# A change to a kernel

A Trainium2 kernel in raw Bass. Each change is traced through the code before it is run; then its result is given, and at the end why.

## The inputs

From the reference program:

~~~python
D_MODEL = 1024
BATCH = 1
SEQ = 256
DEPTH = 2
GRID_W = 64
CTX_LEN = 256
N_MIXERS = 2
N_MAMBA = (DEPTH + 1) // 2
N_HYENA = DEPTH // 2
DEEPNORM_ALPHA = (2 * DEPTH) ** 0.25
DEEPNORM_BETA = (8 * DEPTH) ** -0.25
LN_EPS = 1e-5
RMS_EPS = 1e-5
SSM_INNER = 2 * D_MODEL
SSM_HEAD_DIM = 64
SSM_HEADS = SSM_INNER // SSM_HEAD_DIM
SSM_GROUPS = 4
SSM_STATE = 128
SSM_CHUNK = 128
SSM_CONV = 3
SSM_CONV_DIM = SSM_INNER + 2 * SSM_GROUPS * SSM_STATE
SSM_IN_DIM = SSM_INNER + SSM_CONV_DIM + 2 * SSM_HEADS
HYENA_ORDER = 2
HYENA_SHORT = 3
HYENA_EMB = 33
HYENA_FF = 64
HYENA_INNER_MLPS = 2
HYENA_STEEP_DECAY = 0.3
HYENA_GENTLE_DECAY = 1.5
HYENA_TARGET = 1e-2
HYENA_NORM_EPS = 1e-6
PEER_HEADS = 8
PEER_NKEYS = 128
PEER_EXPERTS = PEER_NKEYS * PEER_NKEYS
PEER_DK = 256
PEER_TOPK = 16
PEER_BLOCK = 128
kernel_name = 'hybrid_ssd_hyena_peer_dit'
~~~

## The kernel

This version passes the check below. Parts that the changes do not touch are left out, as marked.

~~~python
import math
from contextlib import ExitStack
import concourse.bass as bass
from concourse import mybir
F32 = mybir.dt.float32
F32R = mybir.dt.float32r
U32 = mybir.dt.uint32
ACT = mybir.ActivationFunctionType
ALU = mybir.AluOpType
AX = mybir.AxisListType
P = 128
D = 1024
KD = D // P
T = 256
TT = T // P
GRID_W = 64
ROWS = T // GRID_W
# ... lines 18 to 20 left out
INNER = 2 * D
HEADS = 32
HD = 64
GROUPS = 4
HPG = HEADS // GROUPS
GW = HPG * HD
XBC_CT = (INNER + 2 * GROUPS * P) // P
# ... lines 28 to 44 stand in the diff
MASKED = 2.0 ** 100
TINY = 2.0 ** -120
WEIGH_FIRST = (16, 18, 20, 23)
ORDER = 2
HY_EPS = 1e-6
HY_FF = 64
HY_EMB = 33
PH = 8
NK = 128
TOPK = 16
HALVED = 5
BY_TILE = (2, 3)
NROW = 2 * PH
LAST_DOTS = 1
# ... lines 59 to 65 stand in the diff
HYENA_STAGED = (1, 2, 2, 3, 4, 5, 6, 7, 9, 10, 11, 11)
HELD_ROWS = 22
# ... lines 68 to 76 left out
V_CW, V_CB, V_NW = 0, 216, 240
V_HCW, V_HCB, V_HB, V_C, V_AB = 256, 328, 352, 368, 384
# ... lines 79 to 82 left out
C_ID, C_LE, C_GE, C_LT, C_GT, C_ONE, C_IOTA = range(7)
# ... lines 84 to 93 left out
    def use(self, key, bank):
        assert key not in self.where, key
        self.where[key] = (bank, self.count[bank], 0)
        self.count[bank] += 1
    def loop(self, rounds, uses):
        per = [sum(b == bank for _, b in uses) for bank in range(8)]
# ... lines 100 to 107 left out
        bank, base, per = self.where[key]
# ... lines 109 to 121 left out
        self.sem, self.n = sem, 0
# ... lines 123 to 126 left out
def build_program(nc, A, out):
    ctx = ExitStack()
    with ctx:
        build_in(nc, A, out, ctx)
def build_in(nc, A, out, ctx):
    sems = {}
    def sem(name):
        if name not in sems:
            sems[name] = ctx.enter_context(nc.semaphore(name))
# ... lines 136 to 153 stand in the diff
    banks = ctx.enter_context(nc.psum_tensor("bank", [P, 8, 512], F32))
    ps = [banks[:, b, :] for b in range(8)]
    ident = cst[:, C_ID, :]
    with ExitStack() as s:
        sums_later = sb(s, "sum_rows_later", [P, 4, 2 * T], F32R)
    with ExitStack() as s:
        hT = sb(s, "mixer_input_T", [P, KD, 2 * T])
        bcT = sb(s, "BC_T", [P, 8, T])
        work = sb(s, "conv_work_or_state2", [P, 4096])
        btok = sb(s, "B_tokens", [P, 4, GROUPS * P])
        dtb = sb(s, "dt_bias", [2 * HEADS, 1])
        aneg = sb(s, "a_log_rows", [P, 2 * HEADS])
        dskip = sb(s, "d_skip_rows", [P, HEADS])
        dt_t = sb(s, "dt", [P, 4, 2 * HEADS])
        a_t = sb(s, "a", [P, 4, 2 * HEADS])
# ... lines 169 to 175 stand in the diff
                hThi = sb(q, "mixer_input_T_hi", [P, KD, 2 * T], F32R)
                hTlo = sb(q, "mixer_input_T_lo", [P, KD, 2 * T], F32R)
                whi = [sb(q, f"weights_hi{j}", [P, KD, P], F32R) for j in range(2)]
                wlo = [sb(q, f"weights_lo{j}", [P, KD, P], F32R) for j in range(2)]
            with ExitStack() as q:
# ... lines 181 to 183 left out
                xw = [sb(q, f"x_weighted{j}", [P, INNER]) for j in range(2)]
                S1 = sb(q, "state_ctx", [P, 2, INNER])
        with ExitStack() as x:
            sb(x, "first_x_tokens", [P, 2, INNER])
            dtw_split = sb(x, "dt_weights_split", [P, KD, P], F32R)
        with ExitStack() as x:
            sb(x, "first_x_tokens_", [P, 2, INNER])
            out_w = [sb(x, f"out_weights{j}", [P, 2, D]) for j in range(2)]
            uT = sb(x, "output_input_T", [P, TT, INNER // P, P])
            out_w += [sb(x, f"out_weights{j}", [P, 2, D]) for j in range(2, 6)]
# ... lines 194 to 200 stand in the diff
    EM = [EM0, [btok[:, 2 * d:2 * d + 2, :].rearrange("p a b -> p (a b)").rearrange("p (h b) -> p h b", h=HPG) for d in range(2)]]
    cbm = hT[:, 6:8, 0:P]
# ... lines 203 to 206 left out
    step_floor, log_steps = (hT[:, 6 + j, 0:P] for j in range(2))
    one_or_pair = hT[:, 7, P:2 * P]
# ... lines 209 to 218 stand in the diff
    xc = [work[:, 3072 + j * 512:3072 + (j + 1) * 512] for j in range(2)]
    fv = hT[0:HY_FF, 4, 0:8]
    fw1 = hT[0:HY_EMB, 4, 64:128]
    fw2 = hT[0:HY_FF, 4, 128:256].rearrange("p (j b) -> p j b", j=2)
    feat = hT[0:HY_EMB, 5, 0:T]
    hid = hT[0:HY_FF, 0:4, 0:T]
# ... lines 225 to 230 stand in the diff
        prod = sb(s, "dot_products", [P, D])
        dg = [sb(s, f"weight_diagonal{j}", [P, P]) for j in range(DIAG)]
# ... lines 233 to 281 left out
        last = sb(s, f"hyena_weight_block{HYENA_RING - 1}", [P, 2048])
# ... lines 283 to 297 left out
    plan = BankPlan()
    full = [sem(f"bank{b}_full") for b in range(8)]
    read = [sem(f"bank{b}_read") for b in range(8)]
    def plan_peer(l):
# ... lines 302 to 334 left out
        if l == 0:
            for m in range(PIECES):
                for t in range(TT):
                    for side in range(2):
                        plan.use(("hflt", m, t, side), 4 + side)
# ... lines 340 to 356 stand in the diff
    plan.use("sums", 5)
# ... lines 358 to 414 left out
    weight_ring = Ring(wring, [sem(f"weight_block{s}_loaded") for s in range(RING)])
    query_rings = [Ring([w], [sem(f"query_block{b}_loaded")]) for b, w in ((4, late_scores), (5, fc), (6, silu_and_products))]
    hyena_ring = Ring(hring, [sem(f"hyena_weight_block{s}_loaded") for s in range(HYENA_RING)])
    def columns(name, b):
        return A[name][b].rearrange("p (k c) -> p k c", k=KD)
# ... lines 420 to 430 stand in the diff
    def stage(name, b0, aps, done, ring=weight_ring):
        for n, ap in enumerate(aps):
# ... lines 433 to 457 stand in the diff
    stage_ada(1, len(CONV_DOTS) // 2, FRONT_DOTS // 2)
# ... lines 459 to 466 left out
    staged = FRONT_DOTS // 2
    for i, b in enumerate(HYENA_BLOCKS):
        stage("hin", b, [columns("h_in_blocks", b)], lambda n: by_bank(("hu", n)), hyena_ring)
        stage_ada(1, staged, FRONT_DOTS // 2 + HYENA_STAGED[i], hyena_ring)
        staged = FRONT_DOTS // 2 + HYENA_STAGED[i]
# ... lines 472 to 482 left out
    def wait_read(eng, key, i=0):
        b, n = plan(key, i)
        eng.wait_ge(read[b], n + 1)
    def wait_full(eng, key, i=0):
        b, n = plan(key, i)
        eng.wait_ge(full[b], n + 1)
        return b
# ... lines 490 to 492 left out
        before = l * ((UNITS - 1 - slot) // UVR + 1)
# ... lines 494 to 505 left out
    def half_block(name, q):
        ring, n = place[name, q // 2]
        w = ring.buffers[ring.slot(n)[0]]
        return w[:, :].rearrange("p (k c) -> p k c", k=KD)[:, :, (q % 2) * P:(q % 2 + 1) * P]
    def block_in(eng, at):
        ring, n = at
        slot, loaded = ring.slot(n)
        eng.wait_ge(ring.loaded[slot], loaded)
        return ring.buffers[slot]
    def conv_tile(q):
        return CONV_TILES[q]
    def conv_tap(q, i, j):
        c = V_CW + (3 * i + j) * 24 + conv_tile(q)
        return vec[:, c:c + 1]
# ... lines 520 to 530 stand in the diff
                    sp.wait_ge(*ring.done[n - len(ring.buffers)])
                slot = ring.slot(n)[0]
                k = ring.blocks[n].shape[1]
                dst = ring.buffers[slot][:, :].rearrange("p (k c) -> p k c", k=k)
                sp.dma_start(dst, ring.blocks[n]).then_inc(ring.loaded[slot], 16)
        def at(*key):
            return place[key][1]
        def ln_rows(l, j):
            sp.wait_ge(sem("norms_applied"), TT * (2 * l + j))
            sp.dma_start(lnb[:, 0, :], A["ln_g"][l, j].partition_broadcast(P)).then_inc(sem("ln_rows_in"), 16)
            sp.dma_start(lnb[:, 1, :], A["ln_b"][l, j].partition_broadcast(P)).then_inc(sem("ln_rows_in"), 16)
        def ln_row(l):
# ... lines 543 to 569 stand in the diff
            (fv[:, 2:3], A["h_f_b2"][0, 1:2, :].rearrange("o f -> f o")), (fv[:, 3:4], A["h_freq"].rearrange("o f -> f o")),
            (fw1, A["h_f_w1"][0]), (fw2, A["h_f_w2"][0].rearrange("j a b -> a j b")), (feat, A["filter_features"]),
        ]:
            sp.dma_start(dst, src).then_inc(sem("filter_network_in"), 16)
# ... lines 574 to 580 stand in the diff
        wait_full(sp, ("S2", 1, GROUPS - 1))
        for b in (4, 5):
            sp.dma_start(out_w[b], rows("m_out_blocks", b)).then_inc(sem(f"out_weights{b}_in"), 16)
        wait_full(sp, ("yoff", 1, GROUPS - 1, 1))
        for b in (6, 7):
            sp.dma_start(out_w[b], rows("m_out_blocks", b)).then_inc(sem(f"out_weights{b}_in"), 16)
        weights(at("z", 1), at("z", 2) + 1)
        sp.wait_ge(sem("scan_mixed"), 1)
        for b in range(OUT_BLOCKS):
            if b < 4:
                sp.dma_start(out_w[b], rows("m_out_blocks", b)).then_inc(sem(f"out_weights{b}_in"), 16)
            if b + 3 < 8:
                weights(at("z", b + 2) + 1, at("z", b + 3) + 1)
        sp.dma_start(xres[:], A["x"].rearrange("o (t p) d -> p (o t) d", p=P)).then_inc(sem("x_in"), 16)
# ... lines 595 to 597 left out
        def keys(l):
            sp.dma_start(kT[:, :, :], A["p_keys_T"][l].rearrange("p (r k) -> p r k", r=NROW)).then_inc(sem("keys_in"), 16)
# ... lines 600 to 612 left out
        for h in range(2):
            src = columns("wq_blocks0", HALVED)
# ... lines 615 to 654 left out
        for ring in query_rings[1:]:
# ... lines 656 to 664 left out
    def _(pe):
        mm = nc.tensor.matmul
        def begin(key, i=0):
            b, n = plan(key, i)
            pe.wait_ge(read[b], n)
            return b
# ... lines 671 to 679 left out
        def gate_rows(l, j):
            pe.wait_ge(sem("gate_diagonals"), 2 * l + j + 1)
            diagonals = gdiag[:, :] if l else diagonal0[j]
            for h in range(2):
# ... lines 684 to 734 stand in the diff
            for n, terms in enumerate([
# ... lines 736 to 749 left out
        def conv_transposes(r):
            if r in CONV_WITH_CTX:
                n = CONV_WITH_CTX.index(r)
                pe.wait_ge(sem("conv_silu"), r + 1)
                b = begin(("xT", n))
# ... lines 755 to 780 stand in the diff
                j = 3 * d + n
# ... lines 782 to 1198 left out
    def _(pool):
# ... lines 1200 to 1204 left out
        def peer(l):
            for s_ in range(PSTEPS):
                for k in range(TOPK):
# ... lines 1208 to 1221 left out
                    pool.indirect_dma_start(uv[slot][:, :], None, A[f"p_uv{l}"],
                                            bass.IndirectOffsetOnAxis(ap=chosen[:, s_, k:k + 1], axis=0)).then_inc(uv_loaded[slot], 16)
# ... lines 1224 to 1233 stand in the diff
        peer(1)
    @block.scalar
    def _(act):
        f = nc.scalar.activation
# ... lines 1238 to 1284 stand in the diff
            act.wait_ge(sem("scan_rows_in"), 32)
            f(aneg[:], aneg[:], ACT.Exp)
# ... lines 1287 to 1289 left out
            f(dtw[:, 1, :], dtw[:, 1, :], ACT.Exp, scale=-1.0).then_inc(sem("dt_exp"), 1)
        def quad_rows():
            act.wait_ge(sem("scan_constants_in"), 32)
# ... lines 1293 to 1301 stand in the diff
                act.wait_ge(sem("dt_plus_one"), 1)
                f(dtw[:, 3, :], dtw[:, 2, :], ACT.Ln).then_inc(sem("dt_log"), 1)
            elif q == 13:
                b = wait_full(act, "decay")
                f(minus_sums.rearrange("p a h -> p (a h)"), ps[b][:, DC_IF2 * HEADS:(DC_IB3 + 1) * HEADS], ACT.Copy, scale=-1.0)
                f(dec[:, :, :].rearrange("p a b -> p (a b)"), ps[b][:, 0:12 * HEADS], ACT.Exp).then_inc(read[b], 1)
            elif q == 12:
# ... lines 1309 to 1311 left out
                f(a_twice, a_t[:, 2:4, :].rearrange("p c (d h) -> p (c d) h", d=2).unsqueeze(2).to_broadcast([P, 4, 2, HEADS]), ACT.Copy).then_inc(sem("a_twice"), 1)
            elif q == 16:
                copy_out("sums", sums, lambda b: b[0:2 * HEADS, :])
            elif q == XBC_CT:
                f(sums_hi, sums, ACT.Copy).then_inc(sem("sums_hi"), 1)
# ... lines 1317 to 1319 left out
            if q < XBC_CT:
                ct = conv_tile(q)
                c0 = 0 if q in CONV_WITH_CTX else T
                b = wait_full(act, ("xbc", q))
                if q >= 3:
# ... lines 1325 to 1332 stand in the diff
                dst = btok[:, :, (ct - INNER // P) * P:(ct - INNER // P + 1) * P] if ct >= INNER // P else xtok[:, :, ct * P:(ct + 1) * P]
                copy_out(("xT", n), dst, lambda b: b[:, :].rearrange("p (t c) -> p t c", t=4))
            r = q - 2
            if r >= 0:
                wait_read(act, ("xbc", r))
                ct = conv_tile(r)
# ... lines 1339 to 1384 left out
        def normed(g):
            for j in (2 * g, 2 * g + 1):
                b = wait_full(act, ("uT", j))
                for c in range(2):
                    ct = 2 * j + c
                    last = f(uT[:, :, ct, :], ps[b][:, c * T:(c + 1) * T].rearrange("p (t n) -> p t n", t=TT), ACT.Identity,
                             scale=vec[:, V_NW + ct:V_NW + ct + 1])
                last.then_inc(read[b], 1)
        for j in range(8):
# ... lines 1394 to 1396 left out
            if j % 2:
                act.wait_ge(sem("y_gated"), j + 1)
                for t in range(TT):
# ... lines 1400 to 1402 left out
                    f(lnt[:, t, :], yv[:, t, (j // 2) * GW:(j // 2 + 1) * GW], ACT.Square,
                      accum_out=ss[:, n:n + 1]).then_inc(sem("squares_summed"), 1)
# ... lines 1405 to 1569 left out
        def hyena_block(i):
            n = HYENA_BLOCKS[i]
            b = wait_full(act, ("hu", n))
            for c in range(2):
                ct = 2 * n + c
                f(hyena_u(ct), ps[b][:, c * T:(c + 1) * T], ACT.Identity, scale=vec[:, V_HCW + 24 + ct:V_HCW + 24 + ct + 1],
                  bias=vec[:, V_HCB + ct:V_HCB + ct + 1])
# ... lines 1577 to 1600 left out
    def _(dve):
        step = Chain(sem("vector_steps"))
        V = nc.vector
        tt, ts, stt = V.tensor_tensor, V.tensor_scalar, V.scalar_tensor_tensor
        def after(n):
            dve.wait_ge(step.sem, n)
# ... lines 1607 to 1618 stand in the diff
            elif (l, b) == (1, HELD_ROWS):
                dve.wait_ge(sem("held_rows_in"), 32)
# ... lines 1621 to 1634 stand in the diff
            o = V_AB + l * ADA_TILES + part * KD
            after(step(stt(ada[l][:, part, :], ada[l][:, part, :], 1.0 if part in (1, 4) else 0.0, vec[:, o:o + KD], ALU.add, ALU.add)))
        def fold_gain(l, pair):
            o = KD * (2 * l + pair - 1)
            shift, scale = ada[l][:, 3 * pair, :], ada[l][:, 3 * pair + 1, :]
# ... lines 1640 to 1642 left out
        def gate_diagonal(l, j):
            dve.wait_ge(sem("modulation_rows_used"), ada_dots_done[0])
            diagonals = gdiag[:, :] if l else diagonal0[j]
            if l and j:
                wait_full(dve, ("gate", 1, 0, 1))
            tt(diagonals.rearrange("p (k c) -> p k c", k=KD), ident.unsqueeze(1).to_broadcast([P, KD, P]),
               ada[l][:, GATES[j], :].unsqueeze(2).to_broadcast([P, KD, P]), ALU.mult).then_inc(sem("gate_diagonals"), 1)
        def modulate_tile(key, dsts, l, pair, t, banks_=(0, 1)):
            for j in banks_:
# ... lines 1652 to 1656 left out
                last.then_inc(read[b], 1)
# ... lines 1658 to 1661 left out
        def sine_argument(j):
            b = wait_full(dve, ("hid", j))
            ts(hid[:, 1, :], ps[b][0:HY_FF, 0:T], fv[:, j:j + 1], fv[:, 3:4], ALU.add, ALU.mult).then_inc(read[b], 1)
# ... lines 1665 to 1672 left out
            after(n)
# ... lines 1674 to 1711 stand in the diff
            b = wait_full(dve, "dt")
            V.tensor_copy(dtw[:, 0, :], ps[b][:, 0:256]).then_inc(read[b], 1)
        def step_plus_one():
            dve.wait_ge(sem("dt_exp"), 1)
            ts(dtw[:, 2, :], dtw[:, 1, :], 1.0, None, ALU.add).then_inc(sem("dt_plus_one"), 1)
# ... lines 1717 to 1736 left out
            dve.wait_ge(sem("mixer_input_lo"), KD)
# ... lines 1738 to 1755 left out
        def weigh(j):
# ... lines 1757 to 1765 left out
            tt(weighed[j % 3].rearrange("p (h d) -> p h d", h=HEADS), xtok[:, c, :].rearrange("p (h d) -> p h d", h=HEADS),
               bc(wst[:, j, :], HEADS, HD), ALU.mult).then_inc(sem("x_weighted"), 1)
# ... lines 1768 to 1774 left out
        def grid_tap(q, i, j):
# ... lines 1776 to 1778 left out
            r0, r1, c0, c1 = max(0, -di), ROWS - max(0, di), max(0, -dj), GRID_W - max(0, dj)
# ... lines 1780 to 1783 left out
            if (i, j) == (2, 2):
                last.then_inc(read[b], 1)
# ... lines 1786 to 1792 stand in the diff
            elif q == 14:
# ... lines 1794 to 2321 left out
        for part in (3, 4):
# ... lines 2323 to 2342 left out
    fi, c0 = im.copy(), re[:, :P].copy()
# ... lines 2344 to 2390 left out
def channel_columns(np, given):
    def columns(a):
        return a.reshape(-1, P)
    return np.ascontiguousarray(np.concatenate([columns(given[n]) for n in (
        "m_conv_w", "m_conv_b", "m_norm_w", "h_conv_w", "h_conv_b", "h_bias", "c", "c_ctx", "ada_b", "lag_times", "ln_g", "ln_b")]).T)
def column_blocks(np, w):
    return np.ascontiguousarray(w.reshape(KD, P, -1, BLK).transpose(2, 1, 0, 3)).reshape(-1, P, KD * BLK)
def row_blocks(np, w):
    return np.ascontiguousarray(w.reshape(-1, 2, P, w.shape[1]).transpose(0, 2, 1, 3)).reshape(-1, P, 2 * w.shape[1])
INPUTS = ["x", "c", "ctx", "c_ctx", "ada_w", "ada_b", "ln_g", "ln_b", "m_w_in", "m_conv_w", "m_conv_b", "m_a_log",
          "m_dt_bias", "m_d", "m_norm_w", "m_w_out", "h_w_in", "h_conv_w", "h_conv_b", "h_f_w1", "h_f_b1", "h_f_w2",
          "h_f_b2", "h_f_w3", "h_freq", "h_bias", "h_w_out", "p_wq", "p_k1", "p_k2", "p_u", "p_v"]
def kernel(**inputs):
# ... lines 2404 to 2408 left out
    given = {n: np.ascontiguousarray(inputs[n]) for n in INPUTS} | shape_constants(np)
    given["channel_vectors"] = channel_columns(np, given)
    tokens = np.concatenate([given.pop("ctx")[0], given["x"][0]], axis=0)
    given["tokens_T"] = np.ascontiguousarray(tokens.reshape(2 * T, KD, P).transpose(2, 1, 0)).reshape(P, KD * 2 * T)
    w = given["m_w_in"][0][:, INNER + XBC_CT * P:]
    given["dt_weights"] = np.ascontiguousarray(w.reshape(KD, P, 2 * HEADS).transpose(1, 0, 2)).reshape(P, KD * 2 * HEADS)
# ... lines 2415 to 2422 stand in the diff
    given["h_out_blocks"] = row_blocks(np, given["h_w_out"][0])
# ... lines 2424 to 2430 stand in the diff
        given[f"p_uv{l}"] = np.concatenate([u[l], v[l]], axis=1)
    keys = np.concatenate([given.pop("p_k1"), given.pop("p_k2")], axis=1)
    given["p_keys_T"] = np.ascontiguousarray(keys.transpose(0, 3, 1, 2)).reshape(DEPTH, P, NROW * NK)
    for name, a in given.items():
        arrays[f"in_{name}"] = a
        aps[name] = nc.dram_tensor(f"in_{name}", a.shape, mybir.dt.from_np(a.dtype), kind="ExternalInput").ap()
# ... lines 2437 to 2440 left out
~~~

## The check

Each version is built for the chip and then run in the instruction-level simulator with its race detector on. The run must end, and the outputs must be finite and agree with the reference within bounds. A version can fail by a data race, a semaphore race, a deadlock, NaN or inf, wrong values, a read of memory that it has not written, or a refusal by the build. The simulator fills memory that was never written with NaN and refuses most reads of bytes that still belong to an earlier tile.

## Change 1, to the kernel above

~~~diff
--- before.py
+++ after.py
@@ -28,17 +28,18 @@
 CTX_CT = XBC_CT - GROUPS
 GATES = (2, 5)
 PARTS = 6
-ADA_FIRST = (KD + 2, 0)
-FRONT_PARTS = 3
+ADA_FIRST = (2 * KD, 0)
 ADA_TILES = PARTS * KD
-FRONT_ROWS = 3
+FRONT_TILES = 4
+COL = 32
 Z_DOTS = (2,) * 8
 CONV_TILES = (16, 17, 18, 19, 0, 1, 2, 3, 4, 5, 6, 7, 20, 21, 8, 9, 10, 11, 12, 13, 14, 15, 22, 23)
 CONV_WITH_CTX = tuple(q for q, ct in enumerate(CONV_TILES) if ct < CTX_CT)
 OUT_BLOCKS = INNER // P // 2
 CONV_DOTS = tuple((1, m, q) for m, q in enumerate((1, 1, 2, 3, 4, 5, 6, 7, 13, 14, 15, 16, 17, 18)))
 FRONT_DOTS = len(CONV_DOTS) + KD
-HELD_GATE_ROWS = (FRONT_ROWS, FRONT_ROWS + 1)
+HELD_GATE_ROWS = (0, 1)
+SPLITS = 4
 DEFERRED = 2
 SCAN_DOTS = KD - 4
 BIG = 1.0e30
@@ -59,7 +60,7 @@
 BLK = 256
 RING = 4
 HYENA_RING = 5
-LO_BY_VECTOR = 2
+LO_BY_VECTOR = FRONT_TILES
 EARLY_BLOCKS = 2
 HYENA_BLOCKS = (8, 9, 10, 11, 0, 1, 2, 3, 4, 5, 6, 7)
 HYENA_DOTS = (2, 2, 2, 2, 3, 1, 2, 2, 3, 3, 0, 0)
@@ -136,18 +137,22 @@
         return sems[name]
     def sb(scope, name, shape, dt=F32):
         return scope.enter_context(nc.sbuf_tensor(name, shape, dt))
+    def weight_pair(j):
+        with ExitStack() as s:
+            return [sb(s, f"weights_{part}{j}", [P, KD, P], F32R)[:, :, :] for part in ("hi", "lo")]
+    split_pairs = [weight_pair(2)]
     spare_row = sb(ctx, "expert_rows_spare", [P, 2 * D])
     cst = sb(ctx, "constants", [P, 7, P])
     vec = sb(ctx, "channel_vectors", [P, V_COLS])
     xres = sb(ctx, "x_residual", [P, TT, D])
     wring = [sb(ctx, f"weight_block{s}", [P, 2048]) for s in range(RING)]
     lnb = sb(ctx, "ln_gain_bias", [P, 2, D])
+    split_pairs.append(weight_pair(3))
     gate = [sb(ctx, f"gate{j}", [P, D]) for j in range(2)]
-    s_col = sb(ctx, "silu_c_columns", [P, KD, 2])
     silu_and_products = sb(ctx, "silu_c_row_and_products", [P, 2 * D])
     s_row, dotj = (silu_and_products[:, j * D:(j + 1) * D] for j in range(2))
     ada = [sb(ctx, f"modulation_columns{l}", [P, PARTS, KD]) for l in range(DEPTH)]
-    ada_c = sb(ctx, "context_modulation_columns", [P, 2, KD])
+    front_mod = sb(ctx, "front_modulation", [P, KD, 2, 2])
     lnt = sb(ctx, "layer_norm_tmp", [P, 2, 512])
     small = sb(ctx, "layer_norm_small", [P, TT, 24])
     folded = sb(ctx, "folded_bias", [P, KD])
@@ -169,7 +174,7 @@
         dec = sb(s, "decays", [P, 12, HEADS])
         wst = sb(s, "state_weights", [P, 6, HEADS])
         ss = sb(s, "rms", [P, 24])
-        sb(s, "mixer_gap", [P, 64])
+        two_idents = sb(s, "two_identities", [P, 2 * HEADS])
         with ExitStack() as x:
             xtok = sb(x, "x_tokens", [P, 4, INNER])
             with ExitStack() as q:
@@ -194,7 +199,7 @@
     out_w = [bcT[:, :, :].rearrange("p a b -> p (a b)").rearrange("p (k c) -> p k c", k=2),
              btok[:, :, :].rearrange("p a b -> p (a b)").rearrange("p (k c) -> p k c", k=2)] + [w[:, :, :] for w in out_w]
     wdt = xtok[:, 1, 0:KD * 2 * HEADS].rearrange("p (k c) -> p k c", k=KD)
-    dtrow = xtok[0:2 * HEADS, 1, KD * 2 * HEADS:KD * 2 * HEADS + 2 * T]
+    dtrow = xtok[:, 1, KD * 2 * HEADS:KD * 2 * HEADS + 2 * T]
     dthi, dtlo = (dtw_split[:, :, c:c + 2 * HEADS] for c in (0, 2 * HEADS))
     dtw = lnb[:, :, :].rearrange("p a b -> p (a b)")[:, 0:1536].rearrange("p (n c) -> p n c", n=6)
     weighed = [lnb[:, :, :].rearrange("p a b -> p (a b)"), xw[0][:, :], xw[1][:, :]]
@@ -209,10 +214,12 @@
     a_twice = lnt[:, 0, 0:2 * P].rearrange("p (n s h) -> p n s h", n=4, s=2)
     sums, sums_rest = lnt[0:2 * HEADS, 0, :], lnt[:, 1, :]
     sums_hi = EM0[0][0:2 * HEADS, 0:4, :].rearrange("p a b -> p (a b)").bitcast(F32R)
-    front_rows = [w.rearrange("p (m c) -> p m c", m=2) for w in (xw[0][:, :], xw[1][:, :], xtok[:, 3, :])]
     ones_row = lnt[0:1, 0, 0:P]
-    front_parts = [gate[p // 2][0:2, (p % 2) * 512:(p % 2) * 512 + (512, 512, 256)[p]] for p in range(FRONT_PARTS)]
-    c_rows = [s_row[:, :], work[:, 3072:4096]]
+    s_col = lnt[:, 1, 0:KD * COL].rearrange("p (k c) -> p k c", k=KD)
+    front_sums = [lnt[:, j, 256:512] for j in range(2)]
+    front_bias = ss[:, 0:2 * KD].rearrange("p (n k) -> p n k", n=2)
+    group_sum = ss[:, 2 * KD:2 * KD + 2]
+    whi, wlo = zip(*((whi[j][:, :, :], wlo[j][:, :, :]) for j in range(2)), *split_pairs)
     zs = [work[:, j * 512:(j + 1) * 512] for j in range(2)]
     diagonal0 = [work[:, (1 + j) * D:(2 + j) * D] for j in range(2)]
     cacc = [work[:, j * 1024 + 512:j * 1024 + 1024] for j in range(3)]
@@ -225,6 +232,9 @@
     S2 = work[:, :].rearrange("p (a b) -> p a b", a=2)
     yv = xtok[:, 0:2, :]
     gate.append(sb(ctx, "gate2", [P, D]))
+    c_row = gate[2][0:1, :]
+    front_rows = [wring[2][:, :], wring[3][:, :], xres[:, :, :].rearrange("p a b -> p (a b)"), lnb[:, :, :].rearrange("p a b -> p (a b)"),
+                  bcT[:, :, :].rearrange("p a b -> p (a b)"), btok[:, :, :].rearrange("p a b -> p (a b)"), work[:, 0:2048], work[:, 2048:4096]]
     with ExitStack() as s:
         tT = sb(s, "t_T", [P, KD, T])
         qT = [sb(s, f"q_T{j}", [P, 2, T]) for j in range(2)]
@@ -340,17 +350,15 @@
                 plan.use(("hnorm", m), 4)
                 for i in range(5):
                     plan.use(("hspec", m, i), 5 - i % 2)
-    for row in range(2):
-        for h in range(2):
-            plan.use(("c_row", row, h), 4 + 2 * row + h)
-    for p in range(FRONT_PARTS):
-        plan.use(("ada0", p), 1 + p)
-    for n in range(2):
-        plan.use(("ada0_columns", n), 4 + n)
-    plan.use("dt_rows", 5)
-    plan.use("dt", 4)
-    for ct in range(XBC_CT):
-        plan.use(("xbc", ct), ct % 4)
+    for h in range(2):
+        plan.use(("c_row", h), 6 + h)
+    for k in range(KD):
+        plan.use(("front_sums", k), 4 + k % 2)
+        plan.use(("front_columns", k), 6 + k % 2)
+    plan.use("dt_rows", 7)
+    plan.use("dt", 7)
+    for q in range(XBC_CT):
+        plan.use(("xbc", q), q if q < FRONT_TILES + 2 else (q - FRONT_TILES - 2) % 4)
     for n in range(CTX_CT):
         plan.use(("xT", n), 6 + n % 2)
     plan.use("decay", 4)
@@ -420,11 +428,6 @@
     def rows(name, b):
         return A[name][b].rearrange("p (k c) -> p k c", k=2)
     place = {}
-    w_used = sem("weight_blocks_used")
-    used = [0]
-    def by_count():
-        used[0] += 1
-        return w_used, used[0]
     def by_bank(key):
         b, n = plan(key)
         return full[b], n + 1
@@ -433,25 +436,25 @@
             place[name, b0 + n] = ring.add(ap, done(b0 + n))
     def lo_made(q):
         return (sem("first_weights_lo"), q + 1) if q < LO_BY_VECTOR else (sem("weights_lo"), q + 1 - LO_BY_VECTOR)
-    ada_dots = [4 * FRONT_ROWS]
+    ada_dots = [0]
     def stage_ada(l, b0, b1, ring=weight_ring):
         for b in range(b0, b1):
             ada_dots[0] += 2
             place[f"ada{l}_rows", b] = ring.add(rows(f"ada_rows{l}", b), (sem("modulation_rows_used"), ada_dots[0]))
-    stage("ada0", 0, [A["ada_shift"][n].rearrange("p (k c) -> p k c", k=4) for n in range(4)] + [columns("ada_scale", 0)],
-          lambda n: by_bank(("ada0", n // 2)) if n in (1, 3, 4) else by_count())
     for n in range(XBC_CT // 2):
         stage("xbc", n, [columns("m_in_blocks", INNER // BLK + CONV_TILES[2 * n] // 2)], lambda n: lo_made(2 * n + 1))
+        if n == 1:
+            stage("front", 0, [columns("ada_front", k) for k in range(2)], lambda k: by_bank(("front_sums", k)))
         if 1 <= n < 5:
             stage_ada(1, n - 1, n)
         if 6 <= n < 9:
             stage_ada(1, n - 2, n - 1)
-    stage_ada(0, FRONT_ROWS + 2, FRONT_ROWS + 4)
+    stage_ada(0, 2, 4)
     ada_dots[0] += 4
-    staged = FRONT_ROWS + 4
+    staged = 4
     for b in range(8):
         stage("z", b, [columns("m_in_blocks", b)], lambda n: by_bank(("z", n)))
-        upto = FRONT_ROWS + 4 + sum(Z_DOTS[:b + 1]) // 2
+        upto = 4 + sum(Z_DOTS[:b + 1]) // 2
         stage_ada(0, staged, upto)
         staged = upto
     stage_ada(0, staged, staged + 4)
@@ -520,11 +523,9 @@
     block = ctx.enter_context(nc.Block())
     @block.sync
     def _(sp):
-        for row, name in enumerate(("c", "c_ctx")):
-            src = A["c"] if row == 0 else A["c_ctx"].unsqueeze(0)
-            sp.dma_start(lnb[0:1, row, :], src).then_inc(sem(f"c_row{row}_in"), 16)
-            if row == 0:
-                sp.dma_start(vec[:], A["channel_vectors"]).then_inc(sem("vectors_in"), 16)
+        sp.dma_start(vec[:], A["channel_vectors"]).then_inc(sem("vectors_in"), 16)
+        sp.dma_start(c_row, A["c"]).then_inc(sem("c_row_in"), 16)
+        sp.dma_start(cst[:, C_ID, :], A["constants"][:, 0:P]).then_inc(sem("identity_in"), 16)
         def weights(n0, n1, ring=weight_ring):
             for n in range(n0, n1):
                 if n >= len(ring.buffers):
@@ -543,27 +544,21 @@
             sp.wait_ge(sem("norms_applied"), TT * (2 * l + 1))
             sp.dma_start(lnb[0:1, 0, :], A["ln_g"][l, 1:2, :]).then_inc(sem("ln_row_in"), 16)
             sp.dma_start(lnb[0:1, 1, :], A["ln_b"][l, 1:2, :]).then_inc(sem("ln_row_in"), 16)
-        def front(b):
-            sp.dma_start(front_rows[b], rows("ada_rows0", b)).then_inc(sem(f"front_rows{b}_in"), 16)
-        def tokens(n):
-            k = slice(2 * n, 2 * n + 2)
-            sp.dma_start(hT[:, k, :], A["tokens_T"].rearrange("p (k t) -> p k t", k=KD)[:, k, :]).then_inc(sem(f"tokens{n}_in"), 16)
-        front(0)
-        sp.dma_start(cst[:, C_ID, :], A["constants"][:, 0:P]).then_inc(sem("identity_in"), 16)
-        weights(0, 2)
-        front(1)
-        weights(2, 4)
-        front(2)
-        weights(4, 6)
-        for n in range(4):
-            tokens(n)
+        for k in range(KD):
+            if k < 2:
+                weights(at("front", k), at("front", k) + 1)
+            else:
+                sp.dma_start(front_rows[k], A["ada_front"][k]).then_inc(sem(f"front_rows{k}_in"), 16)
+            sp.dma_start(hT[:, k, :], A["tokens_T"][:, k * 2 * T:(k + 1) * 2 * T]).then_inc(sem(f"tokens{k}_in"), 16)
+            if k < FRONT_TILES // 2:
+                weights(at("xbc", k), at("xbc", k) + 1)
         sp.dma_start(wdt, A["dt_weights"].rearrange("p (k c) -> p k c", k=KD)).then_inc(sem("dt_weights_in"), 16)
         sp.dma_start(dtb[:], A["m_dt_bias"].rearrange("o a b -> (a b) o")).then_inc(sem("dt_in"), 16)
-        weights(6, 7)
+        weights(4, 7)
         sp.dma_start(cst[:, 1:7, :], A["constants"][:, P:7 * P].rearrange("p (a b) -> p a b", a=6)).then_inc(sem("constants_in"), 16)
         sp.dma_start(aneg[:], A["m_a_log"].rearrange("o a b -> (o a b)").partition_broadcast(P)).then_inc(sem("scan_rows_in"), 16)
         sp.dma_start(dskip[:], A["m_d"].rearrange("o b -> (o b)").partition_broadcast(P)).then_inc(sem("scan_rows_in"), 16)
-        weights(7, at("ada0_rows", FRONT_ROWS + 2))
+        weights(7, at("ada0_rows", 2))
         sp.wait_ge(sem("mixer_input_lo"), KD)
         for dst, src in [
             (fv[:, 0:1], A["h_f_b1"].rearrange("o f -> f o")), (fv[:, 1:2], A["h_f_b2"][0, 0:1, :].rearrange("o f -> f o")),
@@ -574,7 +569,7 @@
         sp.dma_start(one_or_pair, A["scan_constants"][:, 0:P]).then_inc(sem("scan_constants_in"), 16)
         sp.dma_start(sums_rest[2 * HEADS:P, :], A["scan_constants"][2 * HEADS:P, P:]).then_inc(sem("scan_constants_in"), 16)
         sp.dma_start(xres[:], rows("ada_rows0", HELD_GATE_ROWS[1])).then_inc(sem("held_gate_rows1_in"), 16)
-        weights(at("ada0_rows", FRONT_ROWS + 2), at("z", 0))
+        weights(at("ada0_rows", 2), at("z", 0))
         sp.wait_ge(sem("x_weighted_first_used"), 2)
         sp.dma_start(lnb[:], rows("ada_rows0", HELD_GATE_ROWS[0])).then_inc(sem("held_gate_rows0_in"), 16)
         weights(at("z", 0), at("z", 1))
@@ -684,51 +679,68 @@
                 b = begin(("gate", l, j, h))
                 mm(ps[b][:, :], cst[:, C_ONE, :], diagonals[:, h * 512:(h + 1) * 512], start=True, stop=True).then_inc(full[b], 1)
         pe.wait_ge(sem("ones_row_set"), 1)
-        for row in range(2):
-            pe.wait_ge(sem("silu_c_rows"), row + 1)
-            for h in range(2):
-                b = begin(("c_row", row, h))
-                mm(ps[b][:, :], ones_row, lnb[0:1, row, h * 512:(h + 1) * 512], start=True, stop=True).then_inc(full[b], 1)
-        def front_columns(p):
-            wait_read(pe, ("ada0", p))
-            n = p // 2
-            b = begin(("ada0_columns", n)) if p % 2 == 0 else plan(("ada0_columns", n))[0]
-            for j in range(front_parts[p].shape[1] // P):
-                o = 2 * (4 * (p % 2) + j)
-                last = nc.tensor.transpose(ps[b][:, o:o + 2], front_parts[p][:, j * P:(j + 1) * P], ident[0:2, 0:2])
-            if p:
+        pe.wait_ge(sem("silu_c_row"), 1)
+        for h in range(2):
+            b = begin(("c_row", h))
+            mm(ps[b][:, :], ones_row, c_row[:, h * 512:(h + 1) * 512], start=True, stop=True).then_inc(full[b], 1)
+        def front_products(k):
+            if k < 2:
+                block_in(pe, place["front", k])
+            else:
+                pe.wait_ge(sem(f"front_rows{k}_in"), 16)
+            b = begin(("front_sums", k))
+            for j in range(KD):
+                g = slice(COL * (j % 4), COL * (j % 4 + 1))
+                last = mm(ps[b][g, 0:2 * P], s_col[:, j, :], front_rows[k][:, j * 2 * P:(j + 1) * 2 * P], start=(j < 4), stop=(j >= 4))
+            last.then_inc(full[b], 1)
+        def front_columns(k):
+            wait_read(pe, ("front_sums", k))
+            b = begin(("front_columns", k))
+            for n in range(2):
+                last = mm(ps[b][:, 2 * n:2 * n + 2], front_sums[k % 2][:, n * P:(n + 1) * P], group_sum, start=True, stop=True)
+            last.then_inc(full[b], 1)
+        def input_products(q, k):
+            c0 = 0 if q in CONV_WITH_CTX else T
+            b = begin(("xbc", q)) if k == 0 else plan(("xbc", q))[0]
+            for n, (lhs, rhs) in enumerate(((whi, hThi), (whi, hTlo), (wlo, hThi))):
+                last = mm(ps[b][:, c0:2 * T], lhs[q % SPLITS][:, k, :], rhs[:, k, c0:2 * T], start=(k + n == 0), stop=(k == KD - 1 and n == 2))
+            if k == KD - 1:
                 last.then_inc(full[b], 1)
+        def front_tiles(tiles, k):
+            pe.wait_ge(sem("mixer_input_lo"), k + 1)
+            for q in tiles:
+                if k == 0:
+                    pe.wait_ge(*lo_made(q))
+                input_products(q, k)
         pe.wait_ge(sem("silu_c"), 1)
-        pe.wait_ge(sem("identity_in"), 16)
-        for p in range(FRONT_PARTS):
-            b = begin(("ada0", p))
-            n = front_parts[p].shape[1]
-            for k in range(KD):
-                w = block_in(pe, place["ada0", 2 * p + (k // 4 if p < 2 else 0)])
-                j = k % 4 if p < 2 else k
-                last = mm(ps[b][0:2, 0:n], s_col[:, k, :], w[:, j * n:(j + 1) * n], start=(k == 0), stop=(k == KD - 1))
-                if k == 3:
-                    if p < 2:
-                        last.then_inc(w_used, 1)
-                    if p:
-                        front_columns(p - 1)
-            last.then_inc(full[b], 1)
-        front_columns(FRONT_PARTS - 1)
+        pe.wait_ge(sem("group_sum_set"), 1)
+        for k in range(KD):
+            front_products(k)
+            if k >= 1:
+                front_tiles((0, 1), k - 1)
+            front_columns(k)
+            if 2 <= k <= 4:
+                front_tiles((2, 3), k - 2)
+            if k >= 4:
+                front_tiles((2, 3), k - 1)
+        front_tiles((0, 1), KD - 1)
+        front_tiles((2, 3), KD - 1)
         def step_rows():
             pe.wait_ge(sem("dt_weights_lo"), 1)
             b = begin("dt_rows")
             for k in range(KD):
-                for n, (lhs, rhs) in enumerate(((dthi, hThi), (dthi, hTlo), (dtlo, hThi))):
-                    last = mm(ps[b][0:2 * HEADS, :], lhs[:, k, :], rhs[:, k, :], start=(k + n == 0), stop=(k == KD - 1 and n == 2))
+                for n, rhs in enumerate((hThi, hTlo)):
+                    last = mm(ps[b][:, :], dtw_split[:, k, :], rhs[:, k, :], start=(k + n == 0), stop=(k == KD - 1 and n == 1))
             last.then_inc(full[b], 1)
         def step_columns():
-            pe.wait_ge(sem("constants_in"), 16)
+            pe.wait_ge(sem("two_identities_set"), 1)
             wait_read(pe, "dt_rows")
             b = begin("dt")
             for t in range(4):
-                last = nc.tensor.transpose(ps[b][:, t * 64:(t + 1) * 64], dtrow[:, t * P:(t + 1) * P], ident[0:2 * HEADS, 0:2 * HEADS])
+                last = mm(ps[b][:, t * 64:(t + 1) * 64], dtrow[:, t * P:(t + 1) * P], two_idents[:, :], start=True, stop=True)
             last.then_inc(full[b], 1)
         def decay_sums():
+            pe.wait_ge(sem("constants_in"), 16)
             pe.wait_ge(sem("a_ready"), 1)
             b = begin("decay")
             F, B = slice(0, HEADS), slice(HEADS, 2 * HEADS)
@@ -755,26 +767,21 @@
                 for t in range(4):
                     last = nc.tensor.transpose(ps[b][:, t * P:(t + 1) * P], xc[n % 2][:, t * P:(t + 1) * P], ident)
                 last.then_inc(full[b], 1)
-        for q in range(XBC_CT):
+        step_rows()
+        for q in range(FRONT_TILES, XBC_CT):
             pe.wait_ge(*lo_made(q))
-            b = begin(("xbc", q))
-            c0 = 0 if q in CONV_WITH_CTX else T
             for k in range(KD):
-                if q == 0:
-                    pe.wait_ge(sem("mixer_input_lo"), k + 1)
-                for n, (lhs, rhs) in enumerate(((whi, hThi), (whi, hTlo), (wlo, hThi))):
-                    last = mm(ps[b][:, c0:2 * T], lhs[q % 2][:, k, :], rhs[:, k, c0:2 * T], start=(k + n == 0), stop=(k == KD - 1 and n == 2))
-            last.then_inc(full[b], 1)
-            if q == 1:
-                step_rows()
-            elif q == 3:
+                input_products(q, k)
+            if q == FRONT_TILES:
                 step_columns()
             elif q == 12:
                 decay_sums()
             elif q == 14:
                 running_sums()
-            conv_transposes(q - 3)
-        conv_transposes(XBC_CT - 3)
+            if q >= FRONT_TILES + 2:
+                conv_transposes(q - FRONT_TILES - 2)
+        for r in range(XBC_CT - FRONT_TILES - 2, XBC_CT - 2):
+            conv_transposes(r)
         for d in range(2):
             chunks = (0, 1, 2) if d == 0 else (1, 0, 3)
             for n, c in enumerate(chunks):
@@ -1224,10 +1231,11 @@
             for k in range(TOPK - HALF_ROWS, TOPK):
                 half_rows(l, k, 1, sem(f"expert_values{k - TOPK + HALF_ROWS}_loaded"))
         pool.memset(ones_row, 1.0).then_inc(sem("ones_row_set"), 1)
+        pool.memset(s_col, 0.0).then_inc(sem("silu_c_cleared"), 1)
         for q in range(LO_BY_VECTOR, XBC_CT):
             pool.wait_ge(sem("weights_hi"), q + 1)
-            wait_full(pool, ("xbc", q - 2))
-            pool.tensor_tensor(wlo[q % 2][:, :, :], half_block("xbc", q), whi[q % 2][:, :, :].bitcast(F32), ALU.subtract).then_inc(sem("weights_lo"), 1)
+            wait_full(pool, ("xbc", q - SPLITS))
+            pool.tensor_tensor(wlo[q % SPLITS], half_block("xbc", q), whi[q % SPLITS].bitcast(F32), ALU.subtract).then_inc(sem("weights_lo"), 1)
         peer(0)
         phase_end(pool, 1)
         wait_full(pool, ("hout", 3))
@@ -1238,47 +1246,36 @@
         def copy_out(key, out_, in_=None, func=ACT.Copy, **kw):
             b = wait_full(act, key)
             f(out_, ps[b][:, :] if in_ is None else in_(ps[b]), func, **kw).then_inc(read[b], 1)
-        def silu_row(row):
-            act.wait_ge(sem(f"c_row{row}_in"), 16)
-            f(lnb[0:1, row, :], lnb[0:1, row, :], ACT.Silu).then_inc(sem("silu_c_rows"), 1)
-        silu_row(0)
         act.wait_ge(sem("vectors_in"), 16)
-        f(s_col[:, :, :], vec[:, V_C:V_C + 2 * KD].rearrange("p (j k) -> p k j", j=2), ACT.Silu).then_inc(sem("silu_c"), 1)
-        silu_row(1)
-        for row in range(2):
-            for h in range(2):
-                copy_out(("c_row", row, h), c_rows[row][:, h * 512:(h + 1) * 512])
-        def front_copy(p):
-            copy_out(("ada0", p), front_parts[p], lambda b: b[0:2, 0:front_parts[p].shape[1]])
-        front_copy(0)
-        front_copy(1)
+        act.wait_ge(sem("silu_c_cleared"), 1)
+        f(s_col[:, :, 0:2], vec[:, V_C:V_C + 2 * KD].rearrange("p (j k) -> p k j", j=2), ACT.Silu).then_inc(sem("silu_c"), 1)
+        act.wait_ge(sem("c_row_in"), 16)
+        f(c_row, c_row, ACT.Silu).then_inc(sem("silu_c_row"), 1)
+        for h in range(2):
+            copy_out(("c_row", h), s_row[:, h * 512:(h + 1) * 512])
         def sine(j):
             act.wait_ge(sem("sine_argument"), j + 1)
             f(hid[:, 0, :], hid[:, 3, :], ACT.Sin).then_inc(sem("sine"), 1)
         def gate_copy(l, j):
             for h in range(2):
                 copy_out(("gate", l, j, h), gate[j + l * j][:, h * 512:(h + 1) * 512])
-        def weights_hi(name, hi, q, used):
-            j = len(hi)
-            block_in(act, place[name, q // 2])
-            if q >= j:
-                used(q - j)
-            f(hi[q % j][:, :, :], half_block(name, q), ACT.Copy).then_inc(sem("weights_hi"), 1)
-        def xbc_used(q):
-            wait_full(act, ("xbc", q))
-        weights_hi("xbc", whi, 0, xbc_used)
-        front_copy(2)
-        act.wait_ge(sem("context_columns"), 3)
-        for k in range(KD + 2):
-            if k < KD and k % 2 == 0:
-                act.wait_ge(sem(f"tokens{k // 2}_in"), 16)
-            if k < KD:
-                f(hT[:, k, 0:T], hT[:, k, 0:T], ACT.Identity, scale=ada_c[:, 1, k:k + 1], bias=ada_c[:, 0, k:k + 1]).then_inc(sem("context_modulated"), 1)
-            if k >= 2:
-                act.wait_ge(sem("context_modulated"), k - 1)
-                act.wait_ge(sem("latent_modulated"), k - 1)
-                f(hThi[:, k - 2, :], hT[:, k - 2, :], ACT.Copy).then_inc(sem("mixer_input_hi"), 1)
-        weights_hi("xbc", whi, 1, xbc_used)
+        def weights_hi(q):
+            block_in(act, place["xbc", q // 2])
+            if q >= SPLITS:
+                wait_full(act, ("xbc", q - SPLITS))
+            f(whi[q % SPLITS], half_block("xbc", q), ACT.Copy).then_inc(sem("weights_hi"), 1)
+        def front_split(k):
+            act.wait_ge(sem("latent_modulated"), k + 1)
+            act.wait_ge(sem("context_modulated"), k + 1)
+            f(hThi[:, k, :], hT[:, k, :], ACT.Copy).then_inc(sem("mixer_input_hi"), 1)
+        for k in range(KD):
+            copy_out(("front_sums", k), front_sums[k % 2], lambda b: b[:, 0:2 * P])
+            act.wait_ge(sem(f"tokens{k}_in"), 16)
+            act.wait_ge(sem("front_modulation"), k + 1)
+            f(hT[:, k, 0:T], hT[:, k, 0:T], ACT.Identity, scale=front_mod[:, k, 1, 1:2], bias=front_mod[:, k, 0, 1:2]).then_inc(sem("context_modulated"), 1)
+            front_split(k)
+            for q in range(2 * k, min(2 * k + 2, FRONT_TILES)):
+                weights_hi(q)
         act.wait_ge(sem("dt_weights_in"), 16)
         f(dthi, wdt, ACT.Copy).then_inc(sem("dt_weights_hi"), 1)
         def step_exponential():
@@ -1293,9 +1290,11 @@
             for n in range(2 * GROUPS):
                 f(quad[:, n, :], one_or_pair, ACT.Copy, scale=cst[:, C_IOTA, I_QUAD + n:I_QUAD + n + 1])
         for q in range(XBC_CT + 2):
-            if q == 2:
+            if q == 1:
                 act.wait_ge(sem("dt_in"), 16)
-                copy_out("dt_rows", dtrow, lambda b: b[0:2 * HEADS, :], ACT.Identity, bias=dtb[:, 0:1])
+                b = wait_full(act, "dt_rows")
+                f(dtrow[0:2 * HEADS, :], ps[b][0:2 * HEADS, :], ACT.Identity, bias=dtb[:, 0:1])
+                f(dtrow[2 * HEADS:P, :], ps[b][2 * HEADS:P, :], ACT.Copy).then_inc(read[b], 1)
             elif q == 5:
                 step_exponential()
             elif q == 8:
@@ -1325,8 +1324,8 @@
                     act.wait_ge(sem("conv_silu"), q - 2)
                 f(cacc[q % 3][:, c0:2 * T], ps[b][:, c0:2 * T], ACT.Identity, scale=conv_tap(q, 1, 1),
                   bias=vec[:, V_CB + ct:V_CB + ct + 1]).then_inc(sem("centre_tap"), 1)
-                if q + 2 < XBC_CT:
-                    weights_hi("xbc", whi, q + 2, xbc_used)
+                if q + SPLITS < XBC_CT:
+                    weights_hi(q + SPLITS)
             r = q - 3
             if r in CONV_WITH_CTX:
                 n, ct = CONV_WITH_CTX.index(r), conv_tile(r)
@@ -1607,12 +1606,9 @@
         def bc(ap, n, width):
             return ap.unsqueeze(2).to_broadcast([P, n, width])
         ada_dots_done = [0]
-        def modulation_dot(l, m, row=0):
+        def modulation_dot(l, m):
             b, half_ = divmod(m - ADA_FIRST[l], 2)
-            if l == 0 and b < FRONT_ROWS:
-                dve.wait_ge(sem(f"front_rows{b}_in"), 16)
-                weights_ = front_rows[b][:, half_, :]
-            elif l == 0 and b in HELD_GATE_ROWS:
+            if l == 0 and b in HELD_GATE_ROWS:
                 j = HELD_GATE_ROWS.index(b)
                 dve.wait_ge(sem(f"held_gate_rows{j}_in"), 16)
                 weights_ = held_gate_rows[j][:, half_, :]
@@ -1621,14 +1617,13 @@
                 weights_ = held_rows[half_]
             else:
                 weights_ = block_in(dve, place[f"ada{l}_rows", b])[:, half_ * D:(half_ + 1) * D]
-            if ada_dots_done[0] in (0, 2):
-                for h in range(2):
-                    wait_read(dve, ("c_row", row, h))
             if ada_dots_done[0]:
                 dve.wait_ge(sem("modulation_rows_used"), ada_dots_done[0])
-            o = ada_c if row else ada[l]
-            stt(dotj[:, :], weights_, 1.0, c_rows[row], ALU.mult, ALU.mult,
-                accum_out=o[:, m // KD, m % KD:m % KD + 1]).then_inc(sem("modulation_rows_used"), 1)
+            else:
+                for h in range(2):
+                    wait_read(dve, ("c_row", h))
+            stt(dotj[:, :], weights_, 1.0, s_row, ALU.mult, ALU.mult,
+                accum_out=ada[l][:, m // KD, m % KD:m % KD + 1]).then_inc(sem("modulation_rows_used"), 1)
             ada_dots_done[0] += 1
         def modulation_bias(l, part):
             dve.wait_ge(sem("modulation_rows_used"), ada_dots_done[0])
@@ -1674,38 +1669,24 @@
             ts(hid[:, 3, :], hid[:, 1, :], 3.1415925, -3.1415925, ALU.min, ALU.max).then_inc(sem("sine_argument"), 1)
         def weights_lo(q):
             dve.wait_ge(sem("weights_hi"), q + 1)
-            tt(wlo[q][:, :, :], half_block("xbc", q), whi[q][:, :, :].bitcast(F32), ALU.subtract).then_inc(sem("first_weights_lo"), 1)
+            tt(wlo[q], half_block("xbc", q), whi[q].bitcast(F32), ALU.subtract).then_inc(sem("first_weights_lo"), 1)
         dve.wait_ge(sem("vectors_in"), 16)
-        for b in range(FRONT_ROWS):
-            for row in range(2):
-                for m in range(ADA_FIRST[0] + 2 * b, ADA_FIRST[0] + 2 * b + 2):
-                    modulation_dot(0, m, row)
-        weights_lo(0)
-        e = ADA_FIRST[0] - KD
-        bias = vec[:, V_AB:V_AB + 2 * KD].rearrange("p (n k) -> p n k", n=2)
-        b = wait_full(dve, ("ada0_columns", 0))
-        both = ps[b][:, 0:2 * KD].rearrange("p (k j) -> p k j", j=2)
-        tt(ada_c[:, 0, :], both[:, :, 1], bias[:, 0, :], ALU.add).then_inc(sem("context_columns"), 1)
-        tt(ada[0][:, 0, :], both[:, :, 0], bias[:, 0, :], ALU.add).then_inc(read[b], 1)
-        dve.wait_ge(sem("modulation_rows_used"), ada_dots_done[0])
-        stt(ada_c[:, 1, e:KD], ada_c[:, 1, e:KD], 1.0, bias[:, 1, e:KD], ALU.add, ALU.add).then_inc(sem("context_columns"), 1)
-        n = step(stt(ada[0][:, 1, e:KD], ada[0][:, 1, e:KD], 1.0, bias[:, 1, e:KD], ALU.add, ALU.add))
-        b = wait_full(dve, ("ada0_columns", 1))
-        both = ps[b][:, 0:2 * e].rearrange("p (k j) -> p k j", j=2)
-        stt(ada_c[:, 1, 0:e], both[:, :, 1], 1.0, bias[:, 1, 0:e], ALU.add, ALU.add).then_inc(sem("context_columns"), 1)
-        stt(ada[0][:, 1, 0:e], both[:, :, 0], 1.0, bias[:, 1, 0:e], ALU.add, ALU.add).then_inc(read[b], 1)
-        for c in range(2):
-            wait_read(dve, ("ada0_columns", c))
+        n = step(ts(front_bias[:, 0, :], vec[:, V_AB:V_AB + KD], 0.0, None, ALU.add))
+        n = step(ts(front_bias[:, 1, :], vec[:, V_AB + KD:V_AB + 2 * KD], 1.0, None, ALU.add))
+        dve.wait_ge(sem("identity_in"), 16)
+        V.tensor_reduce(group_sum, ident.rearrange("p (g c) -> p c g", g=4)[:, 0:2, :], AX.X, ALU.add).then_inc(sem("group_sum_set"), 1)
+        tt(two_idents[:, :], ident[:, 0:2 * HEADS], ident[:, 2 * HEADS:P], ALU.add).then_inc(sem("two_identities_set"), 1)
         after(n)
-        for k in range(KD + 3):
-            if k < KD and k % 2 == 0:
-                dve.wait_ge(sem(f"tokens{k // 2}_in"), 16)
-            if k < KD:
-                ts(hT[:, k, T:2 * T], hT[:, k, T:2 * T], ada[0][:, 1, k:k + 1], ada[0][:, 0, k:k + 1], ALU.mult, ALU.add).then_inc(sem("latent_modulated"), 1)
-            if k >= 3:
-                dve.wait_ge(sem("mixer_input_hi"), k - 2)
-                tt(hTlo[:, k - 3, :], hT[:, k - 3, :], hThi[:, k - 3, :].bitcast(F32), ALU.subtract).then_inc(sem("mixer_input_lo"), 1)
-        weights_lo(1)
+        for k in range(KD):
+            b = wait_full(dve, ("front_columns", k))
+            tt(front_mod[:, k, :, :], ps[b][:, 0:4].rearrange("p (n j) -> p n j", n=2), front_bias[:, :, k:k + 1].to_broadcast([P, 2, 2]), ALU.add).then_inc(sem("front_modulation"), 1)
+            dve.wait_ge(sem("front_modulation"), k + 1)
+            dve.wait_ge(sem(f"tokens{k}_in"), 16)
+            ts(hT[:, k, T:2 * T], hT[:, k, T:2 * T], front_mod[:, k, 1, 0:1], front_mod[:, k, 0, 0:1], ALU.mult, ALU.add).then_inc(sem("latent_modulated"), 1)
+            dve.wait_ge(sem("mixer_input_hi"), k + 1)
+            tt(hTlo[:, k, :], hT[:, k, :], hThi[:, k, :].bitcast(F32), ALU.subtract).then_inc(sem("mixer_input_lo"), 1)
+            for q in range(2 * k, min(2 * k + 2, FRONT_TILES)):
+                weights_lo(q)
         dve.wait_ge(sem("dt_weights_hi"), 1)
         tt(dtlo, wdt, dthi.bitcast(F32), ALU.subtract).then_inc(sem("dt_weights_lo"), 1)
         def step_copy():
@@ -1786,7 +1767,7 @@
             else:
                 chain[q] = step(last)
         for q in range(XBC_CT):
-            if q == 4:
+            if q == 3:
                 step_copy()
             elif q == 6:
                 step_plus_one()
@@ -2415,8 +2396,7 @@
     for l in range(DEPTH):
         given[f"ada_rows{l}"] = row_blocks(np, given["ada_w"][l].T[ADA_FIRST[l] * P:])
         given[f"wq_blocks{l}"] = column_blocks(np, given["p_wq"][l])
-    given["ada_shift"] = np.ascontiguousarray(given["ada_w"][0][:, 0:D].reshape(2, 4, P, 2, 512).transpose(3, 0, 2, 1, 4)).reshape(4, P, 4 * 512)
-    given["ada_scale"] = column_blocks(np, given["ada_w"][0][:, D:ADA_FIRST[0] * P])
+    given["ada_front"] = np.ascontiguousarray(given["ada_w"][0][:, 0:2 * D].reshape(KD, P, 2, KD, P).transpose(3, 1, 0, 2, 4)).reshape(KD, P, KD * 2 * P)
     given["m_in_blocks"] = column_blocks(np, given["m_w_in"][0][:, 0:INNER + XBC_CT * P])
     given["m_out_blocks"] = row_blocks(np, given["m_w_out"][0])
     given["h_in_blocks"] = column_blocks(np, given["h_w_in"][0])
@@ -2424,7 +2404,7 @@
     given["filter_weights"] = np.ascontiguousarray(
         given.pop("h_f_w3")[0].reshape(HY_FF, ORDER, 2, 2, 512).transpose(3, 1, 2, 0, 4)).reshape(PIECES, P, 512)
     for name in ("m_conv_w", "m_conv_b", "m_norm_w", "h_conv_w", "h_conv_b", "h_bias", "ada_b", "lag_times",
-                 "ada_w", "p_wq", "m_w_in", "m_w_out", "h_w_in", "h_w_out"):
+                 "ada_w", "p_wq", "m_w_in", "m_w_out", "h_w_in", "h_w_out", "c_ctx"):
         given.pop(name)
     u, v = given.pop("p_u"), given.pop("p_v")
     for l in range(DEPTH):
~~~

### Trace

1. Hunks in order.
- Constants: `ADA_FIRST` becomes (16, 0); `FRONT_TILES`=4, `COL`=32 and `SPLITS`=4 appear; `HELD_GATE_ROWS` becomes (0, 1); `LO_BY_VECTOR`=4.
- Allocation: `weight_pair(2)` and `weight_pair(3)` are opened and closed before `spare_row` and `gate0/1`; `s_col` and `ada_c` leave; `front_mod` arrives; `two_idents` replaces the gap.
- Views: `dtrow` takes 128 rows; `s_col`, `front_sums`, `front_bias`, `group_sum` lie in `lnt` and `ss`; `whi`/`wlo` have four entries; `c_row = gate[2][0:1, :]`; eight `front_rows`.
- Bank plan: `c_row` on 6/7, `front_sums` on 4/5, `front_columns` on 6/7, `dt_rows` and `dt` on 7, `xbc` on 0 to 5 and then on q-6 mod 4.
- Staging: the ring order gains `front` after block 1.
- SP: new load order. PE: `front_products`, `front_columns`, `input_products`, stacked step weights. Pool: clears `s_col`, splits from q=4. ACT and DVE: per-k front pipeline, `step_copy` at q=3. Host: `ada_front`, `c_ctx` dropped.

2. Space. Persistent bytes per partition: `s_col` gave 8*2*4 = 64, `ada_c` gave 2*8*4 = 64, and `front_mod` takes 8*2*2*4 = 128, so the net is 0. `two_idents` is [P, 64], the same as the removed gap. Each weight pair is 2*4096 = 8192 bytes, equal to `spare_row` (2048*4) and to `gate0`+`gate1`. The totals do not move.

3. Front arithmetic. For k, matmul j writes `ps[b][g, 0:256]` with g = partitions 32*(j%4) onward; `s_col[:, j, :]` is [128, 32]. j=0..3 start in four separate quadrants and j=4..7 add to them. The Trainium skill's PSUM page says the start flag clears bits over one bank and the written quadrants, so the groups do not clear each other. Columns 2..31 of `s_col` are zero through `pool.memset(s_col, 0.0)`, which ACT awaits with `silu_c_cleared`. `group_sum[p, c]` sums `ident[p, 32g+c]` over g, giving 1 where p%32 == c. `front_columns` therefore yields [128, 2] per n, and `front_bias` adds shift bias or scale bias+1. Host order `(KD, P, KD * 2 * P)` gives out-tile, input row, j, n, column, which matches `j*2*P` and `n*P`.

4. Does the second start=True in one `front_columns` bank destroy the first result? Only bits are cleared, not data, and neither result accumulates further. Closed.

5. `lnt` views: `ones_row` is row 0 of half 0, floats 0..127; `s_col` is half 1, floats 0..255; `front_sums[j]` is floats 256..511 of half j. They are disjoint. `front_sums[k%2]` is rewritten at k+2 only after `front_sums` k+2 is full; PE issues that after `front_columns` k, and matmuls complete in order.

6. Ring positions: `xbc` 0 and 1 sit at 0 and 1, `front` 0 and 1 at 2 and 3, `xbc` 2 at 4. `wring[2]` and `wring[3]` match `front_rows[0:2]`. Since n < 4, `weights` performs no wait for these four. Block 4 waits on `lo_made(1)`, which is `first_weights_lo` >= 2, the end of the use of slot 0. Slots 2 and 3 are released by `by_bank(("front_sums", k))`.

7. PE order. k=0: products 0, columns 0. k=1: products 1, tiles 0/1 at k=0, columns 1. k=2..4 add tiles 2/3 at 0..2, and k=4..7 add tiles 2/3 at 3..6; the tail does 7. Each tile sees k=0..7 once. Can tiles 2/3 at k=0 block the loop? They need `first_weights_lo` 3 and 4, made by DVE after its k=1 step, which needs nothing from PE later than `front_columns` 1, issued before. No cycle appears. Banks 0 to 3 hold these tiles, and 4 to 7 hold the front work.

8. Step weights: rows 0..63 are dthi products and 64..127 dtlo products; `two_idents` has ones at p%64, so the matmul adds both halves. The bias is added on rows 0..63 only. `dtrow` fully covers its 128 rows through two ACT writes, and `read[b]` rides on the second. ACT is strict FIFO, so the earlier one completes first under the in-order queue; the increment is at any rate after both were issued.

9. `c_row`. Which bytes is `gate[2]`? The line `gate.append(sb(ctx, "gate2", [P, D]))` runs after the `with ExitStack() as s:` holding `hT` has closed. Everything in that scope was freed, and the persistent tensors below it end with `folded`. The holes left by the weight pairs were refilled exactly (step 2). The first tensor of the closed scope is `hT = sb(s, "mixer_input_T", [P, KD, 2 * T])`, so `gate2` takes its first 4096 bytes: `hT[:, 0:2, :]`, with k=0 in bytes 0..2047 and k=1 in 2048..4095. In the old code `gate[2]` was used, as by `gate_copy(1, 1)`, only long after the mixer input was dead.

10. Who touches those bytes now at the start? SP issues `sp.dma_start(c_row, A["c"])` onto partition 0, bytes 0..4095. Then come identity and `weights(at("front", 0), ...)` with no wait (step 6), then `sp.dma_start(hT[:, k, :], ...)` for k=0, which writes partition 0, bytes 0..2047. The k=1 load writes bytes 2048..4095. Between the `c_row` load and either token load SP executes no `wait_ge`.

11. Could the shared SP queue order them? The Trainium skill's DMA page says two DMAs on one engine or queue are not ordered in their writes; only the completion semaphore is. `c_row_in` is awaited by ACT alone. So the writes are unordered.

12. The readers are exposed as well. ACT runs `f(c_row, c_row, ACT.Silu)` and PE reads `c_row[:, h * 512:(h + 1) * 512]`. Neither `silu_c_row` nor `full[6]`/`full[7]` is awaited by SP before tokens 0 and 1. In the other direction, ACT's Silu may write over arrived token values on partition 0. `tokens0_in` gates later users of `hT`, not this one. The old code kept the row in `lnb[0:1, row, :]`, away from `hT`.

13. Other overlays. `front_rows[2]` and `[3]` are `xres` and `lnb`, reloaded only after `mixer_input_lo` >= 8, which follows `front_sums` 7. `front_rows[4..7]` in `bcT`, `btok` and `work` are first overwritten by conv work issued after the front. `whi[2]` on `spare_row` and `whi[3]` on `gate0/1` have their next writers mostly in omitted lines; they are not judged.

14. Weighing. The arithmetic, banks, ring and wait order of the front pipeline hold. The fault is the placement of `c_row` in `gate2`, which is `hT[0, 0:2, :]`, with token loads and the ACT/PE accesses unordered. It is met in the first instructions on any schedule the race detector examines, ahead of the wrong modulation or token values that could result. The forecast is a data race.

Verdict before the run: it fails with a data race (chance of passing: 6 in 100).

### Result

The version failed with a data race.

~~~text
RaceCondition: Single-core race (core 0)
WRITE(mixer_input_T) without proper synchronization with prior op WRITE(gate2) that updates c_row_in to 16, but this WRITE only waited on c_row_in >= 0. Both are SDMA packets (numbered per (queue, engine) ring, over the whole run, in the order their producers registered them): prior is packets on HWDGE queue of SP (qSPDynamicHW) engines 0 (#1 on engine 0); current is packets on HWDGE queue of SP (qSPDynamicHW) engines 0,1,2,3,4,5,6,7,8,9,10,11,12,13,14,15 (#4 on engine 0): same ring (engine 0), but no packet from #1 up to (not including) #4 carries DMB or WB, and a bit on the later packet itse [cut]
Prior Instruction I-53 :  SP DMACopy out=[dt.float32@gate2_set:[[1024, 1], [1, 1024]]] in=[dt.float32@in_c_set:[[1024, 1], [1, 1024]]] queue=qSPDynamicHW mode=Copy oob_is_err=True cce_op=AluOpType.bypass single_packet=False ant_dge_precooked=True  update:S[c_row_in]+=16
Current Instruction I-56 :  SP DMACopy out=[dt.float32@mixer_input_T_set:[[4096, 128], [1, 512]]] in=[dt.float32@in_tokens_T_set:[[4096, 128], [1, 512]]] queue=qSPDynamicHW mode=Copy oob_is_err=True cce_op=AluOpType.bypass single_packet=False ant_dge_precooked=True  update:S[tokens0_in]+=16
~~~

## Why change 1 failed

Another version passed the same check. Against the failing version (the hunks that bear on the fault; 2 others are left out):

~~~diff
--- before.py
+++ after.py
@@ -232,7 +233,7 @@
     S2 = work[:, :].rearrange("p (a b) -> p a b", a=2)
     yv = xtok[:, 0:2, :]
     gate.append(sb(ctx, "gate2", [P, D]))
-    c_row = gate[2][0:1, :]
+    c_row = dotj[0:1, :]
     front_rows = [wring[2][:, :], wring[3][:, :], xres[:, :, :].rearrange("p a b -> p (a b)"), lnb[:, :, :].rearrange("p a b -> p (a b)"),
                   bcT[:, :, :].rearrange("p a b -> p (a b)"), btok[:, :, :].rearrange("p a b -> p (a b)"), work[:, 0:2048], work[:, 2048:4096]]
     with ExitStack() as s:
@@ -1271,7 +1272,7 @@
         for k in range(KD):
             copy_out(("front_sums", k), front_sums[k % 2], lambda b: b[:, 0:2 * P])
             act.wait_ge(sem(f"tokens{k}_in"), 16)
-            act.wait_ge(sem("front_modulation"), k + 1)
+            wait_read(act, ("front_columns", k))
             f(hT[:, k, 0:T], hT[:, k, 0:T], ACT.Identity, scale=front_mod[:, k, 1, 1:2], bias=front_mod[:, k, 0, 1:2]).then_inc(sem("context_modulated"), 1)
             front_split(k)
             for q in range(2 * k, min(2 * k + 2, FRONT_TILES)):
@@ -1679,8 +1680,8 @@
         after(n)
         for k in range(KD):
             b = wait_full(dve, ("front_columns", k))
-            tt(front_mod[:, k, :, :], ps[b][:, 0:4].rearrange("p (n j) -> p n j", n=2), front_bias[:, :, k:k + 1].to_broadcast([P, 2, 2]), ALU.add).then_inc(sem("front_modulation"), 1)
-            dve.wait_ge(sem("front_modulation"), k + 1)
+            tt(front_mod[:, k, :, :], ps[b][:, 0:4].rearrange("p (n j) -> p n j", n=2), front_bias[:, :, k:k + 1].to_broadcast([P, 2, 2]), ALU.add).then_inc(read[b], 1)
+            wait_read(dve, ("front_columns", k))
             dve.wait_ge(sem(f"tokens{k}_in"), 16)
             ts(hT[:, k, T:2 * T], hT[:, k, T:2 * T], front_mod[:, k, 1, 0:1], front_mod[:, k, 0, 0:1], ALU.mult, ALU.add).then_inc(sem("latent_modulated"), 1)
             dve.wait_ge(sem("mixer_input_hi"), k + 1)
~~~

`c_row = gate[2][0:1, :]` puts the conditioning row in `gate2`. That tensor is allocated after the scope of `hT` has closed, so it reuses bytes of `mixer_input_T`. SP starts `sp.dma_start(c_row, A["c"])` (I-53), then, with no wait on `c_row_in`, the k=0 load into `hT[:, k, :]` (I-56). The first writes partition 0 of `gate2`; the second writes 512 floats on all 128 partitions. The message names this write pair and says that the later one "only waited on c_row_in >= 0".

The deciding rule is on the Trainium skill's DMA page: sharing an engine or queue does not order two DMAs' writes; the completion semaphore does. A chip would be harmed too: the row can land over tokens, and tokens can replace the row before `ACT.Silu` or the PE reads it.

`c_row = dotj[0:1, :]` cures this by moving the row off `hT`. The first dot product writes `dotj` only after `wait_read(dve, ("c_row", h))` for both halves. The kernel before the change kept the row in `lnb[0:1, row, :]`, apart from `hT`.

The trace in hindsight. The forecast was right. Steps 9 to 11 decided it.

- Step 7, "No cycle appears": false. `c_row` raises `read[6]` to 1, and `begin(("front_columns", 2))` needs 2. DVE increments only `front_modulation`, so PE stops at k=2: a hang behind the race, not run. Step 14, "wait order of the front pipeline hold", falls with it. The passing version lacks this fault, through `.then_inc(read[b], 1)` and the two `wait_read` calls.
- Step 6, "`xbc` 2 at 4": false. Position 4 is `ada1_rows` 0; `xbc` 2 is at 5. The wait for position 4 was right.

Step 9 inferred the address from the printed order of allocation, in which `folded` comes last before the scopes, and relied on left-out lines for the users of `gate[2]`; the message confirms an overlap, not the exact offset. Step 13 left `whi[2]` and `whi[3]` open.

To carry over. When an early value moves into a tensor allocated after a closed scope, list the loads into the tensors of that scope and find the semaphore wait between them. When PSUM uses join a bank plan, count every `read[b]` increment against each `begin`.
